# A change to a kernel

A Trainium2 kernel in Tile. Each change is traced through the code before it is run; then its result is given, and at the end why.

## The inputs

From the reference program:

~~~python
D_MODEL = 1024
BATCH = 1
SEQ = 1024
DEPTH = 1
DEC_BATCH = 8
DEC_SEQ = 1
PAST_LEN = 8192
PAGE_SIZE = 128
GDN_HEADS = 4
GDN_HEAD_DIM = 128
GDN_WIDTH = GDN_HEADS * GDN_HEAD_DIM
CONV_W = 4
GDN_CHUNK = 64
S5_WIDTH = D_MODEL - GDN_WIDTH
S5_GROUP = 16
S5_GROUPS = S5_WIDTH // S5_GROUP
S5_STATE = 64
MIX_WIDTH = GDN_WIDTH + S5_WIDTH
D_FF = 4 * D_MODEL
N_PROJ = 3 * GDN_WIDTH + GDN_WIDTH + 2 * GDN_HEADS + S5_WIDTH
DN_ALPHA = (2.0 * DEPTH) ** 0.25
DN_BETA = (8.0 * DEPTH) ** -0.25
NORM_EPS = 1e-6
kernel_name = "hymba_gdn_s5_deepnorm_step"
_first_inputs = setup_inputs
~~~

The reference program's inputs, by name, type and shape:

~~~text
x_prompt: float32 [1, 1024, 1024]
x_sample: float32 [8, 1, 1024]
state_gdn: float32 [1, 8, 4, 128, 128]
state_conv: float32 [1, 8, 3, 1536]
state_ssm_re: float32 [1, 8, 32, 64]
state_ssm_im: float32 [1, 8, 32, 64]
w_in: float32 [1, 1024, 2568]
w_conv: float32 [1, 4, 1536]
gdn_a_log: float32 [1, 4]
gdn_dt_bias: float32 [1, 4]
gdn_norm_w: float32 [1, 128]
s5_a_re: float32 [1, 32, 64]
s5_a_im: float32 [1, 32, 64]
s5_b_re: float32 [1, 32, 64, 16]
s5_b_im: float32 [1, 32, 64, 16]
s5_c_re: float32 [1, 32, 16, 64]
s5_c_im: float32 [1, 32, 16, 64]
s5_d: float32 [1, 512]
s5_log_dt: float32 [1, 32]
w_glu: float32 [1, 512, 512]
b_glu: float32 [1, 512]
w_out: float32 [1, 1024, 1024]
ln1_g: float32 [1, 1024]
ln1_b: float32 [1, 1024]
w_ff1: float32 [1, 1024, 4096]
w_ff2: float32 [1, 4096, 1024]
ln2_g: float32 [1, 1024]
ln2_b: float32 [1, 1024]
~~~

## The kernel

This version passes the check below. Parts that the changes do not touch are left out, as marked.

~~~python
import numpy as np
from contextlib import ExitStack
import concourse.bass as bass
import concourse.bacc as bacc
import concourse.tile as tile
from concourse import mybir
from concourse.bass_utils import run_bass_kernel_spmd
F32 = mybir.dt.float32
F32R = mybir.dt.float32r
AF = mybir.ActivationFunctionType
OP = mybir.AluOpType
PSUM = bass.MemoryType.PSUM
DRAM = bass.MemoryType.DRAM
NT = 1032
NP = 1024
BLK = [(0, 344), (344, 344), (688, 344)]
LBLK = [(0, 256), (256, 256), (768, 264), (512, 256)]
PBLK = [(0, 384), (384, 384), (768, 264)]
ALPHA = float(2.0 ** 0.25)
TWO_PI = 2.0 * np.pi
class Kernel:
    def __init__(self, ctx, tc, a):
        self.ctx, self.tc, self.nc, self.a = ctx, tc, tc.nc, a
        pool = lambda name, bufs, **k: ctx.enter_context(tc.tile_pool(name=name, bufs=bufs, **k))
        self.cp = pool("consts", 1)
        self.wp = pool("weights", 3)
        self.bp = pool("big", 16)
        self.dp = pool("scratch", 1, space=DRAM)
    def const(self, name, shape, src=None, dt=F32):
        t = self.cp.tile(shape, dt, name=name, tag=name)
        if src is not None:
            self.nc.sync.dma_start(t, self.a[src])
        return t
    def big(self, name, dt=F32, pool=None):
        return (pool or self.bp).tile([128, NT], dt, name=name, tag="big")
    def role(self, name, tag, bufs, dt=F32):
        return self.pa.tile([128, NT], dt, name=name, tag=tag, bufs=bufs)
    def cv(self, name, dt=F32):
        return self.role(name, "cv", 2, dt)
    def qk(self, name, dt=F32):
        return self.role(name, "qkv", 12, dt)
    def zt(self, name):
        return self.zp.tile([128, 384], F32, name=name, tag="zt")
    def psum(self, mm, sm, ch=0):
        if getattr(self, "ps_ctx", None):
            self.ps_ctx.close()
        self.ps_ctx = ExitStack()
        p = lambda name, n: self.ps_ctx.enter_context(
            self.tc.tile_pool(name=name, bufs=n, space=PSUM, reuse_waits="tile"))
        self.mm, self.sm = p("mm", mm), p("sm", sm)
        self.ch = p("ch", ch) if ch else None
    def psm(self, name="ps"):
        return self.sm.tile([128, 512], F32, name=name, tag="sm")
    def pch(self, name="pc"):
        return self.ch.tile([128, 512], F32, name=name, tag="ch")
    def tmp(self, name, n, dt=F32, bufs=2, p=128):
        return self.tp.tile([p, n], dt, name=name, tag=name, bufs=bufs)
    def split(self, src, hi, lo, scale=None, lo_eng=None):
        nc = self.nc
        if scale is None:
            nc.scalar.activation(hi, src, AF.Copy)
            (lo_eng or nc.vector).tensor_tensor(lo, src, hi.bitcast(F32), op=OP.subtract)
        else:
            nc.scalar.activation(hi, src, AF.Copy, scale=scale)
            nc.vector.scalar_tensor_tensor(lo, src, scale, hi.bitcast(F32), op0=OP.mult, op1=OP.subtract)
    def load_w(self, src, pool=None, raws=None):
        nc = self.nc
        raw = (raws or self.wp).tile([128, 512], F32, name="wraw", tag="wraw", bufs=2)
        nc.sync.dma_start(raw, src)
        if pool is None:
            hi = self.wp.tile([128, 512], F32R, name="whi", tag="whi")
            lo = self.wp.tile([128, 512], F32R, name="wlo", tag="wlo")
        else:
            hi, lo = pool
        self.split(raw, hi, lo, lo_eng=self.wlo)
        r = lambda z: z.rearrange("p (k m) -> p k m", m=128)
        return r(hi), r(lo)
    def load_w8(self, src):
        return [self.load_w(src[:, 0:512]), self.load_w(src[:, 512:1024])]
    def dense(self, w, mov, c0, n, ps):
        self.dense_k([(w, mov, c0, n, ps)])
    def dense_k(self, units):
        nc = self.nc
        last = 4 * len(units[0][0]) - 1
        for k in range(last + 1):
            for w, mov, c0, n, ps in units:
                hi, lo = w[k // 4]
                mh, ml = mov[k]
                mh, ml = mh[:, c0:c0 + n], ml[:, c0:c0 + n]
                nc.tensor.matmul(ps, hi[:, k % 4, :], mh, start=(k == 0), stop=False)
                nc.tensor.matmul(ps, hi[:, k % 4, :], ml, start=False, stop=False)
                nc.tensor.matmul(ps, lo[:, k % 4, :], mh, start=False, stop=(k == last))
    def mmps(self, n):
        return self.mm.tile([128, 512], F32, name="mm", tag="mm")[:, :n]
    def load_x(self, k):
        raw = self.cv("xraw")
        self.nc.sync.dma_start(raw, self.a["xT"][k])
        hi, lo = self.big("xhi", F32R), self.big("xlo", F32R)
        self.split(raw, hi, lo)
        self.xs.append((hi, lo))
    def setup(self):
        nc = self.nc
        c = self.const
        wba = self.sp.tile([128, 64], F32, name="wba", tag="wba")
        nc.sync.dma_start(wba, self.a["wba"])
        self.ident = c("ident", [128, 128], "ident")
        self.mask32 = c("mask32", [128, 128], "mask32")
        self.maskneg = c("maskneg", [128, 128], "maskneg")
        self.tri = c("tri", [128, 128], "tri")
        self.e16 = c("e16", [16, 8], "e16")
        self.e96 = c("e96", [96, 32], "e96")
        self.wconv = c("wconv", [128, 12, 4], "wconv")
        self.hist = c("hist", [128, 12, 3, 8], "hist")
        self.dtb = c("dtb", [128, 36], "dtb")
        self.alog = c("alog", [128, 36], "alog")
        self.gnw = c("gnw", [128, 1], "gnw")
        self.bglu = c("bglu", [128, 4], "bglu")
        self.lnp = c("lnp", [128, 4, 8], "lnp")
        self.ones = c("ones", [128, 128])
        nc.vector.memset(self.ones, 1.0)
        self.onesd = c("onesd", [128, 128])
        nc.vector.memset(self.onesd, 1.0 / 1024)
        self.mhalf = c("mhalf", [128, 1])
        nc.vector.memset(self.mhalf, -0.5)
        self.phalf = c("phalf", [128, 8])
        nc.vector.memset(self.phalf, 0.5)
        self.sraw = c("sraw", [128, 12, 8])
        self.ncp = c("ncp", [128, 12, 3])
        self.w16h = c("w16h", [128, 8, 16], dt=F32R)
        w3 = wba.rearrange("p (k m) -> p k m", m=8)
        nc.scalar.activation(self.w16h[:, :, 0:8], w3, AF.Copy)
        nc.vector.tensor_tensor(self.w16h[:, :, 8:16], w3, self.w16h[:, :, 0:8].bitcast(F32), op=OP.subtract)
    def ba(self):
        nc = self.nc
        c = self.const
        ab = self.cv("ab")[:16]
        for c0, n in BLK:
            ps = self.mmps(n)[:16]
            for k in range(8):
                for j in range(2):
                    nc.tensor.matmul(ps, self.w16h[:, k, :], self.xs[k][j][:, c0:c0 + n],
                                     start=(k == 0 and j == 0), stop=(k == 7 and j == 1))
            nc.scalar.activation(ab[:, c0:c0 + n], ps, AF.Copy)
        pp = self.psm()
        pt = pp[:, :64].rearrange("p (c v) -> p c v", v=8)
        for i in range(8):
            nc.tensor.matmul(pt[:, i, :], ab[:, 128 * i:128 * i + 128], self.e16, start=True, stop=True)
        nc.tensor.matmul(pp[:8, 64:72], ab[:, 1024:1032], self.e16, start=True, stop=True)
        bl = c("bl", [128, 36])
        al = c("al", [128, 36])
# ... lines 151 to 158 left out
        v.tensor_scalar(bl, bl, -80.0, None, op0=OP.max)
        nc.scalar.activation(bl, bl, AF.Exp, scale=-1.0)
        v.tensor_scalar(bl, bl, 1.0, None, op0=OP.add)
        v.reciprocal(self.beta, bl)
        v.tensor_tensor(al, al, self.dtb, op=OP.add)
        e, d, s, t, p = (c(n, [128, 36]) for n in ("spe", "spd", "sps", "spt", "spp"))
        nc.scalar.activation(d, al, AF.Abs)
        nc.scalar.activation(e, d, AF.Exp, scale=-1.0)
        v.tensor_scalar(d, e, 2.0, None, op0=OP.add)
        v.reciprocal(d, d)
# ... lines 169 to 179 left out
        ps = self.psm()
# ... lines 181 to 190 left out
        self.edl = c("edl", [128, 32])
        v.tensor_tensor(self.edl, ps[:, 32:64], self.gc, op=OP.subtract)
        nc.scalar.activation(self.edl, self.edl, AF.Exp)
        self.s2 = c("s2", [128, 32])
        self.n4 = c("n4", [128, 32])
        self.edec = c("edec", [128, 32])
# ... lines 197 to 199 left out
    def conv_tile(self, t):
        nc = self.nc
        w = self.load_w8(self.a["win"][t])
        raw = self.cv("craw")
        nc.gpsimd.memset(raw[:, 0:3], 0.0)
        for c0, n in BLK:
            ps = self.mmps(n)
            self.dense(w, self.xs, c0, n, ps)
            m = min(n, NP - c0)
            nc.scalar.activation(raw[:, 3 + c0:3 + c0 + m], ps[:, :m], AF.Copy)
            if m < n:
                nc.scalar.activation(self.sraw[:, t, :], ps[:, m:], AF.Copy)
        nc.gpsimd.tensor_scalar(self.ncp[:, t, :], raw[:, 1024:1027], 1.0, None, op0=OP.mult)
        out = self.qk("cx")[:, :NP]
        cw = self.wconv
        nc.scalar.activation(out, raw[:, 0:NP], AF.Copy, scale=cw[:, t, 0:1])
        for j in (1, 2, 3):
            nc.vector.scalar_tensor_tensor(out, raw[:, j:j + NP], cw[:, t, j:j + 1], out, op0=OP.mult, op1=OP.add)
        th = raw[:, 0:NP]
        nc.scalar.activation(th, out, AF.Tanh, scale=0.5)
        nc.scalar.activation(th, th, AF.Identity, bias=self.ones[:, 0:1])
        nc.gpsimd.tensor_tensor(out, th, out, op=OP.mult)
        return out
    def z_tile(self, h):
        nc = self.nc
        w = self.load_w8(self.a["win"][12 + h])
        z = self.big("mixo", pool=self.zpool)
        for c0, n in BLK:
            ps = self.mmps(n)
            self.dense(w, self.xs, c0, n, ps)
            th = self.zt("zt")[:, :n]
            nc.scalar.activation(th, ps, AF.Tanh, scale=0.5)
            nc.vector.scalar_tensor_tensor(z[:, c0:c0 + n], th, 1.0, ps, op0=OP.add, op1=OP.mult)
        return z
    def gdn_prep(self, h, q, k, v, pool):
        nc = self.nc
        V = nc.vector
        uq = []
        for half in range(2):
            p = self.pch()
            for i in range(4):
                c = 4 * half + i
                nc.tensor.transpose(p[:, 128 * i:128 * i + 128], q[:, 128 * c:128 * c + 128], self.ident)
            for i in range(4):
                hc = 8 * h + 4 * half + i
# ... lines 245 to 300 left out
    def gdn_invert(self, uqs):
        nc = self.nc
        V = nc.vector
        du = self.dp.tile([16, 4, 32, 32], F32, name="du", tag="du", bufs=2)
        dy = self.dp.tile([16, 4, 32, 32], F32, name="dy", tag="dy", bufs=2)
        for hi in range(2):
# ... lines 307 to 316 left out
        py = self.cv("py")[:64, :1024]
# ... lines 318 to 320 left out
        pt = self.gp.tile([64, 256], F32, name="pt", tag="pt", bufs=1)
# ... lines 322 to 329 left out
    def gdn_merge(self, uqs, dy):
        nc = self.nc
        V = nc.vector
        lo, up = slice(0, 64), slice(64, 128)
        R = range(2)
        b4 = lambda z: z.rearrange("p (c i) -> p c i", i=128)
        b64 = lambda z: z[:, :256].rearrange("p (c i) -> p c i", i=64)
        for hi in R:
# ... lines 338 to 383 left out
    def gdn_chain(self, heads, qkv, pre, zs):
        nc = self.nc
        V = nc.vector
        S = {h: None for h in heads}
        late = None
        for c in range(8):
# ... lines 390 to 433 left out
            if late:
                late()
            def late(c=c, cs=cs, col=col, o=o):
                p = self.pch()
                for i, h in enumerate(heads):
                    nc.tensor.transpose(p[:, 128 * i:128 * i + 128], o[h], self.ident)
                for i, h in enumerate(heads):
                    V.scalar_tensor_tensor(zs[h][:, cs], p[:, 128 * i:128 * i + 128], self.gnw, zs[h][:, cs],
                                           op0=OP.mult, op1=OP.mult)
# ... lines 443 to 453 left out
    def gdn_sample(self, zs):
        nc = self.nc
        V = nc.vector
        arena = self.qk("arena")
        used = [0]
        def c(name, shape):
            n = int(np.prod(shape[1:]))
            z = arena[:shape[0], used[0]:used[0] + n]
            used[0] += n
            assert used[0] <= NT
            if len(shape) == 3:
                z = z.rearrange("p (a b) -> p a b", b=shape[2])
            if len(shape) == 4:
                z = z.rearrange("p (a b c) -> p a b c", b=shape[2], c=shape[3])
            return z
# ... lines 469 to 480 left out
        nc.scalar.activation(t, y, AF.Tanh, scale=0.5)
# ... lines 482 to 484 left out
        sq = c("ssq_s", [128, 64])
# ... lines 486 to 495 left out
        qk = c("qk_s", [128, 32, 2])
# ... lines 497 to 535 left out
        pv = kq.rearrange("p v r -> p r v")
# ... lines 537 to 540 left out
        V.tensor_tensor(vw, vw, beta, op=OP.mult)
        V.tensor_tensor(o, pv[:, :, 1], eg, op=OP.mult)
        V.tensor_tensor(t32, vw, p2[:, 0:32], op=OP.mult)
        V.tensor_tensor(o, o, t32, op=OP.add)
        V.tensor_tensor(t32, o, o, op=OP.mult)
# ... lines 546 to 562 left out
        rows = self.zp.tile([96, 384], F32R, name="rows", tag="zt")[:, :256]
        nc.scalar.activation(rows, p[:96, 0:256], AF.Copy)
        for s, cs in ((slice(64, 96), slice(0, 128)), (slice(32, 64), slice(128, 256))):
# ... lines 566 to 580 left out
    def s5_params(self):
        nc = self.nc
        V, G = nc.vector, nc.gpsimd
        sp = self.sp
        C = lambda name, shape, src=None: self._s5c(name, shape, src)
# ... lines 586 to 598 left out
        G.tensor_tensor(dt, et, ldt, op=OP.pow)
        V.tensor_tensor(er, are, dt, op=OP.mult)
        V.tensor_scalar(er, er, -87.0, 87.0, op0=OP.max, op1=OP.min)
        G.tensor_tensor(er, et, er, op=OP.pow)
        V.tensor_tensor(x, aim, dt, op=OP.mult)
        MAGIC = 12582912.0
        V.tensor_scalar(y, x, float(1.0 / TWO_PI), MAGIC, op0=OP.mult, op1=OP.add)
        V.tensor_scalar(y, y, MAGIC, None, op0=OP.subtract)
# ... lines 607 to 618 left out
        def renorm(a, b):
            V.tensor_tensor(t1, a, a, op=OP.mult)
            V.tensor_tensor(t2, b, b, op=OP.mult)
            V.tensor_tensor(t1, t1, t2, op=OP.add)
            V.tensor_scalar(m, t1, -0.5, 1.5, op0=OP.mult, op1=OP.add)
            V.tensor_tensor(a, a, m, op=OP.mult)
            V.tensor_tensor(b, b, m, op=OP.mult)
        def cmul(o, a, b, w1, w2, nb=None):
            (orr, oi), (ar, ai), (br, bi) = o, a, b
            V.tensor_tensor(w1, ar, br, op=OP.mult)
            V.tensor_tensor(w2, ai, bi, op=OP.mult)
            V.tensor_tensor(orr, w1, w2, op=OP.subtract)
            V.tensor_tensor(w1, ar, bi, op=OP.mult)
            V.tensor_tensor(w2, ai, br, op=OP.mult)
            V.tensor_tensor(oi, w1, w2, op=OP.add)
# ... lines 634 to 640 left out
        w1, w2 = (sp.tile([128, 32, 16], F32, name="w5", tag="t5", bufs=3) for _ in range(2))
# ... lines 642 to 646 left out
        V.tensor_tensor(self.rho, er, er, op=OP.mult)
        V.tensor_tensor(self.rho, self.rho, self.rho, op=OP.mult)
        V.tensor_tensor(self.rho, self.rho, self.rho, op=OP.mult)
        fr, fi = n("fr"), n("fi")
        V.tensor_tensor(t1, are, are, op=OP.mult)
        V.tensor_tensor(t2, aim, aim, op=OP.mult)
        V.tensor_tensor(t1, t1, t2, op=OP.add)
# ... lines 654 to 657 left out
        V.tensor_tensor(fr, fr, m, op=OP.mult)
        V.tensor_tensor(fi, fi, m, op=OP.mult)
# ... lines 660 to 666 left out
        for tab, cnt in ((self.plo, 16), (self.phi, 8)):
# ... lines 668 to 687 left out
    def _s5c(self, name, shape, src=None):
        t = self.sp.tile(shape, F32, name=name, tag=name, bufs=1)
        if src is not None:
            self.nc.sync.dma_start(t, self.a[src])
        return t
    def stmp(self, name, n):
        return self.sp.tile([128, n], F32, name=name, tag=name, bufs=2)
    def u_tiles(self, ts):
        units, out = [], []
        for t in ts:
            w = self.load_w8(self.a["win"][16 + t])
            for b, (c0, n) in enumerate(BLK):
                units.append((w, self.xs, c0, n, (self.mmps(n) if t == ts[0] else self.psm()[:, :n])))
        return units
    def u_evac(self, ts, units):
        nc = self.nc
        dus = []
        for i, t in enumerate(ts):
            ut = self.cv("ut")
            u3 = ut[:, :NP].rearrange("p (s c) -> p s c", c=128)
            for b, (c0, n) in enumerate(BLK):
                ps = units[3 * i + b][4]
                m = min(n, NP - c0) // 8
                nc.scalar.activation(u3[:, :, 43 * b:43 * b + m], ps[:, :8 * m].rearrange("p (c s) -> p s c", s=8),
                                     AF.Copy)
                if 8 * m < n:
                    nc.scalar.activation(ut[:, NP:NT], ps[:, 8 * m:], AF.Copy)
            du = self.dp.tile([128, NT], F32, name="us", tag="us", bufs=4)
            nc.sync.dma_start(du, ut)
            dus.append(du)
        return dus
    def u_tile(self, t):
        units = self.u_tiles([t])
        for u in units:
            self.dense_k([u])
        return self.u_evac([t], units)[0]
    def s5_part(self, t, du):
        nc = self.nc
        V, G = nc.vector, nc.gpsimd
        sp = self.sp
        g0 = 4 * t
        gs = slice(g0, g0 + 4)
        rows = slice(64 * (t % 2), 64 * (t % 2) + 64)
        sb = lambda name, shape, bufs=1: sp.tile(shape, F32, name=name, tag=name, bufs=bufs)
        U = sb("U", [128, 4, 144], 2)
        G.memset(U[:, :, 0:8], 0.0)
        G.memset(U[:, :, 136:144], 0.0)
        dv = du[rows, 0:NP].rearrange("(g c) (s t) -> s c g t", c=16, t=128)
        ds = du[rows, NP:NT].rearrange("(g c) b -> c g b", c=16)
        for s in range(8):
            nc.sync.dma_start(U[16 * (7 - s):16 * (7 - s) + 16, :, 8:136], dv[s])
        nc.sync.dma_start(U[0:16, :, 0:8], ds)
        nc.sync.dma_start(U[112:128, :, 136:144], ds)
        def load(name, src, sg=None):
            z = sb(name, [128, 4, 16], 2)
            nc.sync.dma_start(z, self.a[src][:, gs, :])
            if sg is not None:
                G.tensor_scalar(z, z, sg, None, op0=OP.mult)
            return z
        B, iB = load("B", "bnat"), load("iB", "bswp", self.sgn)
# ... lines 748 to 751 left out
        w1, w2 = sb("bw1", [128, 4, 16]), sb("bw2", [128, 4, 16])
        fr3, fi3 = (z[:, gs, None].to_broadcast([128, 4, 16]) for z in (self.fr, self.fi))
        V.tensor_tensor(w1, fr3, B, op=OP.mult)
        V.tensor_tensor(w2, fi3, iB, op=OP.mult)
        V.tensor_tensor(Bb, w1, w2, op=OP.add)
        V.tensor_tensor(w1, fr3, iB, op=OP.mult)
        V.tensor_tensor(w2, fi3, B, op=OP.mult)
        V.tensor_tensor(iBb, w1, w2, op=OP.subtract)
        sh = [128, 4, 8, 16]
        lr = lambda a, b: self.lpr[:, gs, a:b, None].to_broadcast([128, 4, b - a, 16])
        li = lambda a, b: self.lpi[:, gs, a:b, None].to_broadcast([128, 4, b - a, 16])
        bc = lambda z, k: z[:, :, None, :].to_broadcast([128, 4, k, 16])
        t5 = lambda: sb("t5", [128, 4, 8, 16], 3)
        nat, tm = t5(), t5()
        V.tensor_tensor(nat, lr(0, 8), bc(Bb, 8), op=OP.mult)
        G.tensor_tensor(tm, li(0, 8), bc(iBb, 8), op=OP.mult)
        V.tensor_tensor(nat, nat, tm, op=OP.add)
# ... lines 769 to 771 left out
        for g in range(4):
            nc.tensor.transpose(p[:, g, :], nat[:, g].rearrange("p k c -> p (k c)"), self.ident)
        nc.scalar.activation(T1, p, AF.Copy)
        nc.scalar.activation(T2[:, :, 0:64], p[:, :, 64:128], AF.Copy)
        nc.scalar.activation(T2[:, :, 64:128], p[:, :, 0:64], AF.Copy, scale=-1.0)
        V1 = sb("V1", [128, 4, 9, 16], 2)
        V2 = sb("V2", [128, 4, 8, 16], 2)
# ... lines 779 to 781 left out
        G.tensor_tensor(tm, li(1, 9), bc(iC, 8), op=OP.mult)
        V.tensor_tensor(V1[:, :, 1:9, :], V1[:, :, 1:9, :], tm, op=OP.subtract)
        tm = t5()
        V.tensor_tensor(V2, lr(1, 9), bc(iC, 8), op=OP.mult)
        G.tensor_tensor(tm, li(1, 9), bc(C0, 8), op=OP.mult)
        V.scalar_tensor_tensor(V2.rearrange("p g k c -> p (g k c)"), V2.rearrange("p g k c -> p (g k c)"), -1.0,
                               tm.rearrange("p g k c -> p (g k c)"), op0=OP.mult, op1=OP.subtract)
        MT = sb("MT", [128, 4, 128], 2)
        G.memset(MT, 0.0)
        kt = sp.tile([16, 4, 128], F32, name="kt", tag="t5", bufs=3)
# ... lines 792 to 797 left out
        for s in range(8):
            nc.sync.dma_start(MT[16 * (7 - s):16 * (7 - s) + 16, :, 16 * s:128], kt[:, :, 0:128 - 16 * s])
        cs, sn = sb("cs", sh), sb("sn", sh)
        hi = lambda i: self.phi[i][:, gs, :, None].to_broadcast(sh)
        lo = lambda i: self.plo[i][:, gs, None, :].to_broadcast(sh)
        tm = t5()
        V.tensor_tensor(cs, hi(0), lo(0), op=OP.mult)
        G.tensor_tensor(tm, hi(1), lo(1), op=OP.mult)
        V.tensor_tensor(cs, cs, tm, op=OP.subtract)
        tm = t5()
        V.tensor_tensor(sn, hi(0), lo(1), op=OP.mult)
        G.tensor_tensor(tm, hi(1), lo(0), op=OP.mult)
        V.tensor_tensor(sn, sn, tm, op=OP.add)
        cs3, sn3 = (z.rearrange("p g a b -> p g (a b)") for z in (cs, sn))
        nc.scalar.activation(self.clast[:, gs], cs3[:, :, 127], AF.Copy)
        nc.scalar.activation(self.slast[:, gs], sn3[:, :, 127], AF.Copy)
        ge = sb("ge", [128, 4, 136])
        hin = []
        for j in range(2):
            h1 = self.psm()[:, :272].rearrange("p (g m) -> p g m", m=136)
            h2 = self.psm()[:, :272].rearrange("p (g m) -> p g m", m=136)
            hin.append((h1, h2))
            for i in range(2):
                g = 2 * j + i
                nc.tensor.matmul(h1[:, i, :], T1[:, g, :], U[:, g, 0:136], start=True, stop=True)
                nc.tensor.matmul(h2[:, i, :], T2[:, g, :], U[:, g, 0:136], start=True, stop=True)
        for j in range(2):
            pr = slice(2 * j, 2 * j + 2)
            h1, h2 = hin[j]
            b1 = self.stmp("s5b1", 256).rearrange("p (g m) -> p g m", m=128)
# ... lines 828 to 833 left out
            for i in range(2):
                g = g0 + 2 * j + i
                V.tensor_tensor_scan(b2[:, i, :], self.rho[:, g:g + 1].to_broadcast([128, 128]), b1[:, i, :], 0.0,
                                     op0=OP.mult, op1=OP.add)
            V.tensor_tensor(Hc[:, :, 1:128], b2[:, :, 0:127], cs3[:, pr, 0:127], op=OP.mult)
# ... lines 839 to 854 left out
    def s5_states(self):
        nc = self.nc
        V = nc.vector
        C = lambda name, shape: self._s5c(name, shape)
        ps = self.psm()
        nc.tensor.matmul(ps[:, 0:32], self.jmat, self.glast, start=True, stop=True)
        V.tensor_tensor(self.slast, ps[:, 0:32], self.slast, op=OP.mult)
        V.tensor_tensor(self.clast, self.glast, self.clast, op=OP.mult)
        V.tensor_tensor(self.clast, self.clast, self.slast, op=OP.add)
        nc.sync.dma_start(self.a["ssm_p"], self.clast)
        w = self.sp.tile([128, 32, 8], F32, name="ssmw", tag="t5", bufs=3)
        ih0 = self.sp.tile([128, 32, 8], F32, name="ih0", tag="t5", bufs=3)
        nc.sync.dma_start(ih0, self.a["h0s"])
        V.tensor_scalar(ih0, ih0, self.sgn, None, op0=OP.mult)
        V.tensor_tensor(w, self.lpr[:, :, 1:2].to_broadcast([128, 32, 8]), self.h0, op=OP.mult)
        V.tensor_tensor(self.hinS, self.hinS, w, op=OP.add)
        V.tensor_tensor(w, self.lpi[:, :, 1:2].to_broadcast([128, 32, 8]), ih0, op=OP.mult)
        V.tensor_tensor(self.hinS, self.hinS, w, op=OP.add)
        nc.sync.dma_start(self.a["ssm_s"], self.hinS)
    def glu(self):
        nc = self.nc
        V = nc.vector
        ys = []
        raws = []
        for t in range(4):
# ... lines 880 to 883 left out
            self.split(raw, hi, lo)
            ys.append((hi, lo))
            raws.append(raw)
        for n_ in range(4):
            w = [self.load_w(self.a["wglu"][n_])]
            for c0, n in PBLK:
                ps = self.mmps(n)
                self.dense(w, ys, c0, n, ps)
                th = self.zt("zt")[:, :n]
                nc.scalar.activation(th, ps, AF.Tanh, scale=0.5, bias=self.bgh[:, n_:n_ + 1])
                rw = raws[n_][:, c0:c0 + n]
                V.scalar_tensor_tensor(rw, th, 1.0, rw, op0=OP.add, op1=OP.mult)
        return raws
    def glu_split(self, raws):
        out = []
        for n_ in range(4):
            new = (lambda m: self.qk(m, F32R), lambda m: self.big(m, F32R, self.gp),
                   lambda m: self.big(m, F32R, self.gp), lambda m: self.cv(m, F32R))[n_]
            hi, lo = new("msh"), new("msl")
            out.append((hi, lo))
            h3, l3 = (z[:, :NP].rearrange("p (c s) -> p c s", s=8) for z in (hi, lo))
            self.split(raws[n_][:, :NP].rearrange("p (s c) -> p c s", c=128), h3, l3, scale=0.5)
            self.split(raws[n_][:, NP:NT], hi[:, NP:NT], lo[:, NP:NT], scale=0.5)
        return out
    def layer_norm(self, acc, c0, n, gi, emit):
        nc = self.nc
        V, G = nc.vector, nc.gpsimd
        cs = slice(c0, c0 + n)
        def tree(items, name):
            s = self.tmp(name, 344)[:, :n]
            s2 = self.tmp(name + "b", 344)[:, :n]
            V.tensor_tensor(s, items[0], items[1], op=OP.add)
            G.tensor_tensor(s2, items[2], items[3], op=OP.add)
            V.tensor_tensor(s, s, items[4], op=OP.add)
            V.tensor_tensor(s, s, items[5], op=OP.add)
            G.tensor_tensor(s2, s2, items[6], op=OP.add)
            V.tensor_tensor(s, s, items[7], op=OP.add)
            V.tensor_tensor(s, s, s2, op=OP.add)
            return s
        s = tree([acc[i][:, cs] for i in range(8)], "lns")
        mean = self.psm()[:, :n]
        nc.tensor.matmul(mean, self.onesd, s, start=True, stop=True)
        ds, sqs = [], None
        s2 = self.tmp("lnq", 344, bufs=1)[:, :n]
        for i in range(8):
            d = acc[i][:, cs]
            V.tensor_tensor(d, d, mean, op=OP.subtract)
            if i == 0:
                nc.scalar.activation(s2, d, AF.Square)
            else:
                sq = self.tmp("lnsq", 344)[:, :n]
                nc.scalar.activation(sq, d, AF.Square)
                (G if i % 2 else V).tensor_tensor(s2, s2, sq, op=OP.add)
            ds.append(d)
        pv = self.psm()
        rs = self.tmp("lnrs", 3)
        nch = (n + 127) // 128
        for j in range(nch):
            m = min(128, n - 128 * j)
            nc.tensor.matmul(pv[:m, j:j + 1], s2[:, 128 * j:128 * j + m], self.onesd[:, 0:1], start=True, stop=True)
            V.tensor_scalar(rs[:m, j:j + 1], pv[:m, j:j + 1], 1e-6, None, op0=OP.add)
            G.tensor_tensor(rs[:m, j:j + 1], rs[:m, j:j + 1], self.mhalf[:m, 0:1], op=OP.pow)
        rb = self.psm()[:, :n]
        for j in range(nch):
            m = min(128, n - 128 * j)
            nc.tensor.transpose(rb[:, 128 * j:128 * j + m], rs[:m, j:j + 1].to_broadcast([m, 128]),
                                self.ident[:m, :m])
        for i in range(8):
            x = self.zt("lnx")[:, :n]
            V.tensor_tensor(x, ds[i], rb, op=OP.mult)
            emit(i, x, self.lnp[:, gi, i:i + 1], self.lnp[:, gi + 1, i:i + 1])
    def run(self):
        nc, tc = self.nc, self.tc
        V, G = nc.vector, nc.gpsimd
        pool = lambda name, bufs, **k: tc.tile_pool(name=name, bufs=bufs, reuse_waits="tile", **k)
        self.pa = self.ctx.enter_context(pool("phase", 1, side="right"))
        self.ysd = self.dp.tile([4, 128, NT], F32, name="ysd", tag="ysd")
        self.xs = []
        self.wlo = nc.gpsimd
        self.psum(3, 5)
        sp_ctx = pool("s5", 1)
        self.sp = sp_ctx.__enter__()
        w = []
        ps = []
        for t in (0, 1):
            w.append([None, None])
        units = []
        w[0][0] = self.load_w(self.a["win"][16][:, 0:512])
        self.load_x(0)
        w[1][0] = self.load_w(self.a["win"][17][:, 0:512])
        for k in (1, 2, 3):
            self.load_x(k)
        w[0][1] = self.load_w(self.a["win"][16][:, 512:1024])
        self.load_x(4)
        w[1][1] = self.load_w(self.a["win"][17][:, 512:1024])
        for k in (5, 6, 7):
            self.load_x(k)
        for t in (0, 1):
            for c0, n in BLK:
                units.append((w[t], self.xs, c0, n, (self.mmps(n) if t == 0 else self.psm()[:, :n])))
        self.setup()
        self.bgh = self.const("bgh", [128, 4])
        V.tensor_scalar(self.bgh, self.bglu, 0.5, None, op0=OP.mult)
        self.jmat = self.const("jmat", [128, 128], "jmat")
        self.s5_params()
        self.dense_k(units)
        dus = self.u_evac((0, 1), units)
        self.ba()
        qkv, zs = {}, {}
        conv = lambda h: [self.conv_tile(4 * p + h) for p in range(3)]
        for t in range(4):
            self.s5_part(2 * t, dus[t])
            if t < 2:
                dus.append(self.u_tile(2 + t))
            self.s5_part(2 * t + 1, dus[t])
            qkv[t] = conv(t)
        self.s5_states()
        sp_ctx.__exit__(None, None, None)
        self.psum(2, 3, 3)
        self.zp = self.ctx.enter_context(pool("common", 4))
        z_ctx = pool("zs", 4)
        self.zpool = z_ctx.__enter__()
        with pool("gdn", 4) as self.gp:
            self.tp = self.gp
            self.y0 = [self.gp.tile([128, 4, 128], F32, name="y0%d" % i, tag="y0%d" % i, bufs=1) for i in range(2)]
# ... lines 1009 to 1025 left out
            self.gdn_chain((2, 3), qkv, pre, zs)
            acc = self.out1(mixs)
        mixo = self.mixo(zs)
        z_ctx.__exit__(None, None, None)
        self.lp = self.ctx.enter_context(pool("big2", 1))
        self.tp = self.lp
        self.wlo = nc.vector
        self.psum(5, 3)
        x1 = self.out2(mixo, acc)
        self.ff(acc, x1)
    def slot(self, name, pool, tag, bufs):
        return pool.tile([128, NT], F32R, name=name, tag=tag, bufs=bufs)
    def x1slot(self, name, which):
        if which == "L":
            return self.slot(name, self.lp, "x1", 6)
        return {"Q": self.qk, "C": self.cv, "B": self.big}[which](name, F32R)
    def mixo(self, zs):
        out = []
        for h in range(4):
            hi, lo = self.big("moh", F32R), self.big("mol", F32R)
            self.split(zs[h], hi, lo, scale=0.5)
            out.append((hi, lo))
        return out
    def out1(self, mixs):
        nc = self.nc
        acc = []
        for n_ in range(8):
            w = [self.load_w(self.a["wout"][1, n_])]
            ac = self.big("acc")
            for c0, n in BLK:
                ps = self.mmps(n)
                self.dense(w, mixs, c0, n, ps)
                xr = self.zt("xr")[:, :n]
                nc.sync.dma_start(xr, self.a["xT"][n_][:, c0:c0 + n])
                nc.vector.scalar_tensor_tensor(ac[:, c0:c0 + n], xr, ALPHA, ps,
                                               op0=OP.mult, op1=OP.add)
            acc.append(ac)
        return acc
    def resident(self, src, slots, raws=None):
        ws = []
        for n_ in range(8):
            z = slots[n_]
            ws.append([self.load_w(src[n_], pool=(z[:, 0:512], z[:, 512:1024]), raws=raws)])
        return ws
    def out2(self, mixo, acc):
        nc = self.nc
        V, G = nc.vector, nc.gpsimd
        ws = self.resident(self.a["wout"][0], [self.qk("wr", F32R) for _ in range(8)])
        x1 = []
        for b, (c0, n) in enumerate(BLK):
            for n_ in range(8):
                ps = self.mmps(n)
                self.dense(ws[n_], mixo, c0, n, ps)
                V.tensor_tensor(acc[n_][:, c0:c0 + n], acc[n_][:, c0:c0 + n], ps, op=OP.add)
            slots = [self.x1slot("x1", w) for w in ("QQQQCC", "LLLLLL", "BBBBBB")[b]]
            xb = [tuple(slots[(2 * k + l) // 3][:, 344 * ((2 * k + l) % 3):344 * ((2 * k + l) % 3) + 344]
                        for l in range(2)) for k in range(8)]
            x1.append(xb)
            def emit(i, x, g, bb):
                hi, lo = xb[i]
                nc.scalar.activation(hi, x, AF.Identity, scale=g, bias=bb)
                nc.scalar.activation(x, x, AF.Identity, scale=g, bias=bb)
                G.tensor_tensor(lo, x, hi.bitcast(F32), op=OP.subtract)
                nc.scalar.activation(acc[i][:, c0:c0 + n], x, AF.Copy, scale=ALPHA)
            self.layer_norm(acc, c0, n, 0, emit)
        return x1
    def ff(self, acc, x1):
        nc = self.nc
        V, G = nc.vector, nc.gpsimd
        cnt = 0
        for gr in range(8):
            hs = []
            if gr == 7:
                ws = self.resident(self.a["wff2"][gr], [self.x1slot("wr", w) for w in "QQQQQQBB"], self.lp)
            for f in range(4):
                w = self.load_w8(self.a["wff1"][4 * gr + f])
                hh, hl = ((self.qk(m, F32R) if cnt % 5 < 4 else self.slot(m, self.lp, "h", 2)) for m in ("hh", "hl"))
                cnt += 1
                hs.append((hh, hl))
                for b, (c0, n) in enumerate(BLK):
                    ps = self.mmps(n)
                    self.dense(w, x1[b], 0, n, ps)
                    r = self.zt("ffr")[:, :n]
                    nc.scalar.activation(r, ps, AF.Relu)
                    h = self.tmp("ffh", 344)[:, :n]
                    G.tensor_tensor(h, r, r, op=OP.mult)
                    nc.scalar.activation(hh[:, c0:c0 + n], h, AF.Copy)
                    V.tensor_tensor(hl[:, c0:c0 + n], h, hh[:, c0:c0 + n].bitcast(F32), op=OP.subtract)
            if gr < 7:
                for n_ in range(8):
                    w = [self.load_w(self.a["wff2"][gr, n_])]
                    for c0, n in BLK:
                        ps = self.mmps(n)
                        self.dense(w, hs, c0, n, ps)
                        V.tensor_tensor(acc[n_][:, c0:c0 + n], acc[n_][:, c0:c0 + n], ps, op=OP.add)
            else:
                gb = [self.x1slot("gb", "L").bitcast(F32)[:, :1024] for _ in range(2)]
                self.psum(2, 6)
                for z, src in zip(gb, ("ln2g", "ln2b")):
                    nc.sync.dma_start(z, self.a[src])
                for c0, n in LBLK:
                    for n_ in range(8):
                        ps = self.mmps(n)
                        self.dense(ws[n_], hs, c0, n, ps)
                        V.tensor_tensor(acc[n_][:, c0:c0 + n], acc[n_][:, c0:c0 + n], ps, op=OP.add)
                    for t0 in range(c0, c0 + n, 128):
                        self.layer_norm_out(acc, t0, min(128, c0 + n - t0), gb)
    def layer_norm_out(self, acc, t0, m, gb):
        nc = self.nc
        V, G = nc.vector, nc.gpsimd
        st = self.tmp("lost", 16, bufs=4)[:m]
        col = lambda i: st[:, i:i + 1]
        ps = [self.psm()[:m] for _ in range(2)]
        for i in range(8):
            nc.tensor.transpose(ps[i // 4][:, 128 * (i % 4):128 * (i % 4) + 128], acc[i][:, t0:t0 + m], self.ident)
        for j in range(2):
            V.tensor_reduce(col(j), ps[j], axis=mybir.AxisListType.X, op=OP.add)
        nmean = col(2)
        V.tensor_scalar(nmean, col(0), col(1), -1.0 / 1024, op0=OP.add, op1=OP.mult)
        for j in range(2):
            nc.scalar.activation(self.tmp("lojunk", 512, bufs=1)[:m], ps[j], AF.Square, bias=nmean,
                                 accum_out=col(3 + j))
        rs, nb = col(5), col(6)
        V.tensor_tensor(rs, col(3), col(4), op=OP.add)
        V.tensor_scalar(rs, rs, 1.0 / 1024, 1e-6, op0=OP.mult, op1=OP.add)
        G.tensor_tensor(rs, rs, self.mhalf[:m], op=OP.pow)
        V.tensor_tensor(nb, nmean, rs, op=OP.mult)
        y = self.x1slot("yt", "B").bitcast(F32)[:m, :1024]
        nc.scalar.activation(y[:, 0:512], ps[0], AF.Identity, scale=rs, bias=nb)
        V.tensor_scalar(y[:, 512:1024], ps[1], rs, nb, op0=OP.mult, op1=OP.add)
        for j in range(2):
            h = slice(512 * j, 512 * j + 512)
            V.tensor_tensor(y[:, h], y[:, h], gb[0][:m, h], op=OP.mult)
            (G, V)[j].tensor_tensor(y[:, h], y[:, h], gb[1][:m, h], op=OP.add)
            nc.sync.dma_start(self.a["y"][t0:t0 + m, h], y[:, h])
def _layout(inp):
    f = lambda n: np.asarray(inp[n])
    o = {}
    x = np.concatenate([f("x_prompt")[0], f("x_sample")[:, 0]], axis=0)
    o["xT"] = x.T.reshape(8, 128, NT)
    w = f("w_in")[0]
    def tiles(w, kt):
        k, n = w.shape
        return w.reshape(k // (128 * kt), kt, 128, n // 128, 128).transpose(0, 3, 2, 1, 4).reshape(
            k // (128 * kt), n // 128, 128, kt * 128)
    o["win"] = tiles(np.concatenate([w[:, :2048], w[:, 2056:]], axis=1), 8)[0]
    o["wba"] = w[:, 2048:2056].reshape(8, 128, 8).transpose(1, 0, 2).reshape(128, 64)
    o["wglu"] = tiles(f("w_glu")[0], 4)[0]
    o["wout"] = tiles(f("w_out")[0], 4)
    o["wff1"] = tiles(f("w_ff1")[0], 8)[0]
    o["wff2"] = tiles(f("w_ff2")[0], 4)
    o["wconv"] = f("w_conv")[0].reshape(4, 12, 128).transpose(2, 1, 0)
    o["hist"] = f("state_conv")[0].reshape(8, 3, 12, 128).transpose(3, 2, 1, 0)
    rep = lambda v: np.broadcast_to(np.concatenate([np.repeat(v, 8), v]), (128, 36))
    o["dtb"] = rep(f("gdn_dt_bias")[0])
    o["alog"] = rep(f("gdn_a_log")[0])
    o["gnw"] = f("gdn_norm_w")[0].reshape(128, 1)
    o["bglu"] = f("b_glu")[0].reshape(4, 128).T
    o["lnp"] = np.stack([f(n)[0].reshape(8, 128).T for n in ("ln1_g", "ln1_b", "ln2_g", "ln2_b")], axis=1)
    o["ln2g"], o["ln2b"] = (np.broadcast_to(f(n)[0], (128, 1024)) for n in ("ln2_g", "ln2_b"))
    o["sgdn"] = f("state_gdn")[0].transpose(1, 2, 0, 3)
    two = lambda p, q: np.concatenate([p, q], axis=0)
    are, aim = f("s5_a_re")[0].T, f("s5_a_im")[0].T
    o["are"], o["aim"] = two(are, are), two(aim, aim)
    o["ldt"] = np.broadcast_to(f("s5_log_dt")[0], (128, 32))
    br, bi = (f(n)[0].transpose(1, 0, 2) for n in ("s5_b_re", "s5_b_im"))
    o["bnat"], o["bswp"] = two(br, bi), two(bi, br)
    cr, ci = (f(n)[0].transpose(2, 0, 1) for n in ("s5_c_re", "s5_c_im"))
    o["cnat"], o["cswp"] = two(cr, ci), two(ci, cr)
    hr, hi = (f(n)[0].transpose(2, 1, 0) for n in ("state_ssm_re", "state_ssm_im"))
    o["h0"], o["h0s"] = two(hr, hi), two(hi, hr)
    d = f("s5_d")[0].reshape(32, 16)
    dsk = np.zeros((16, 32, 16), np.float32)
    dsk[np.arange(16), :, np.arange(16)] = d.T
    o["dsk"] = dsk
    i = np.arange(128)
    o["ident"] = np.eye(128)
    o["tri"] = i[:, None] <= i[None, :]
    o["maskneg"] = np.where(i[:, None] <= i[None, :], 0.0, -200.0)
    o["mask32"] = i[:, None] // 32 < i[None, :] // 32
    o["e16"] = np.concatenate([np.eye(8), np.eye(8)], axis=0)
    o["e96"] = np.concatenate([np.eye(32)] * 3, axis=0)
    o["eye32"] = np.broadcast_to(np.eye(32).reshape(1, 1024), (64, 1024))
    j = np.zeros((128, 128))
    j[np.arange(64, 128), np.arange(64)] = -1.0
    j[np.arange(64), np.arange(64, 128)] = 1.0
    o["jmat"] = j
    return {k: np.ascontiguousarray(v, dtype=np.float32) for k, v in o.items()}
_OUT = {"y": (NT, 1024), "gdn_p": (4, 128, 128), "conv_p": (128, 12, 3), "ssm_p": (128, 32),
        "gdn_s": (4, 128, 8, 128), "conv_s": (128, 12, 3, 8), "ssm_s": (128, 32, 8)}
def build(nc, arrays):
    a = {k: nc.dram_tensor("in_" + k, v.shape, F32, kind="ExternalInput").ap() for k, v in arrays.items()}
    for k, s in _OUT.items():
        a[k] = nc.dram_tensor("out_" + k, s, F32, kind="ExternalOutput").ap()
    with tile.TileContext(nc, schedule_with_timeline_sim=True) as tc:
        with ExitStack() as ctx:
            k = Kernel(ctx, tc, a)
            k.run()
            k.ps_ctx.close()
def finish(r):
    y = np.asarray(r["y"])
    conv_p = np.asarray(r["conv_p"]).transpose(2, 1, 0).reshape(1, 1, 3, 1536)
    conv_s = np.asarray(r["conv_s"]).transpose(3, 2, 1, 0).reshape(1, 8, 3, 1536)
    sp = np.asarray(r["ssm_p"])
    ss = np.asarray(r["ssm_s"])
    c = np.ascontiguousarray
    return (c(y[None, :NP]), c(y[NP:, None]), np.asarray(r["gdn_p"])[None, None], c(conv_p),
            c(sp[:64].T)[None, None], c(sp[64:].T)[None, None],
            c(np.asarray(r["gdn_s"]).transpose(2, 0, 1, 3))[None], c(conv_s),
            c(ss[:64].transpose(2, 1, 0))[None], c(ss[64:].transpose(2, 1, 0))[None])
def kernel(**inputs):
    arrays = _layout(inputs)
    nc = bacc.Bacc("TRN2", target_bir_lowering=False, num_devices=1)
    build(nc, arrays)
    r = run_bass_kernel_spmd(nc, [{"in_" + k: v for k, v in arrays.items()}], core_ids=[0])
    return finish({k: r.results[0]["out_" + k] for k in _OUT})
~~~

## The check

Each version is built for the chip and then run in the instruction-level simulator with its race detector on. The run must end, and the outputs must be finite and agree with the reference within bounds. A version can fail by a data race, a semaphore race, a deadlock, NaN or inf, wrong values, a read of memory that it has not written, or a refusal by the build. The simulator fills memory that was never written with NaN and refuses most reads of bytes that still belong to an earlier tile. Tile gives a tile its slot at its first write; tiles of one tag take their slots in the order in which the code first writes them, while other ready work may be reordered; a deadlock over slots is found when the kernel is built.

## Change 1, to the kernel above

~~~diff
--- before.py
+++ after.py
@@ -14,7 +14,7 @@
 NT = 1032
 NP = 1024
 BLK = [(0, 344), (344, 344), (688, 344)]
-LBLK = [(0, 256), (256, 256), (768, 264), (512, 256)]
+LBLK = [(0, 256), (768, 264), (256, 256), (512, 256)]
 PBLK = [(0, 384), (384, 384), (768, 264)]
 ALPHA = float(2.0 ** 0.25)
 TWO_PI = 2.0 * np.pi
@@ -905,53 +905,54 @@
             self.split(raws[n_][:, :NP].rearrange("p (s c) -> p c s", c=128), h3, l3, scale=0.5)
             self.split(raws[n_][:, NP:NT], hi[:, NP:NT], lo[:, NP:NT], scale=0.5)
         return out
-    def layer_norm(self, acc, c0, n, gi, emit):
+    def layer_norm_x1(self, acc, c0, n, xb):
         nc = self.nc
         V, G = nc.vector, nc.gpsimd
-        cs = slice(c0, c0 + n)
-        def tree(items, name):
+        items = [acc[i][:, c0:c0 + n] for i in range(8)]
+        def total(a, name):
             s = self.tmp(name, 344)[:, :n]
             s2 = self.tmp(name + "b", 344)[:, :n]
-            V.tensor_tensor(s, items[0], items[1], op=OP.add)
-            G.tensor_tensor(s2, items[2], items[3], op=OP.add)
-            V.tensor_tensor(s, s, items[4], op=OP.add)
-            V.tensor_tensor(s, s, items[5], op=OP.add)
-            G.tensor_tensor(s2, s2, items[6], op=OP.add)
-            V.tensor_tensor(s, s, items[7], op=OP.add)
+            V.tensor_tensor(s, a[0], a[1], op=OP.add)
+            G.tensor_tensor(s2, a[2], a[3], op=OP.add)
+            V.tensor_tensor(s, s, a[4], op=OP.add)
+            V.tensor_tensor(s, s, a[5], op=OP.add)
+            G.tensor_tensor(s2, s2, a[6], op=OP.add)
+            V.tensor_tensor(s, s, a[7], op=OP.add)
             V.tensor_tensor(s, s, s2, op=OP.add)
             return s
-        s = tree([acc[i][:, cs] for i in range(8)], "lns")
+        s = total(items, "lns")
         mean = self.psm()[:, :n]
         nc.tensor.matmul(mean, self.onesd, s, start=True, stop=True)
-        ds, sqs = [], None
-        s2 = self.tmp("lnq", 344, bufs=1)[:, :n]
+        sq = [None] * 4
+        acc2 = [self.tmp("lnq%d" % j, 344, bufs=1)[:, :n] for j in range(2)]
         for i in range(8):
-            d = acc[i][:, cs]
+            d = items[i]
             V.tensor_tensor(d, d, mean, op=OP.subtract)
-            if i == 0:
-                nc.scalar.activation(s2, d, AF.Square)
+            if i < 2:
+                nc.scalar.activation(acc2[i], d, AF.Square)
             else:
-                sq = self.tmp("lnsq", 344)[:, :n]
-                nc.scalar.activation(sq, d, AF.Square)
-                (G if i % 2 else V).tensor_tensor(s2, s2, sq, op=OP.add)
-            ds.append(d)
-        pv = self.psm()
-        rs = self.tmp("lnrs", 3)
-        nch = (n + 127) // 128
-        for j in range(nch):
-            m = min(128, n - 128 * j)
-            nc.tensor.matmul(pv[:m, j:j + 1], s2[:, 128 * j:128 * j + m], self.onesd[:, 0:1], start=True, stop=True)
-            V.tensor_scalar(rs[:m, j:j + 1], pv[:m, j:j + 1], 1e-6, None, op0=OP.add)
-            G.tensor_tensor(rs[:m, j:j + 1], rs[:m, j:j + 1], self.mhalf[:m, 0:1], op=OP.pow)
+                q = self.tmp("lnsq", 344, bufs=3)[:, :n]
+                nc.scalar.activation(q, d, AF.Square)
+                (G if i in (2, 4, 6) else V).tensor_tensor(acc2[i % 2], acc2[i % 2], q, op=OP.add)
+        V.tensor_tensor(acc2[1], acc2[1], acc2[0], op=OP.add)
+        m = n // 4
+        pv = self.psm()[:m, 0:4]
+        for j in range(4):
+            nc.tensor.matmul(pv[:, j:j + 1], acc2[1][:, m * j:m * j + m], self.onesd[:, 0:1], start=True, stop=True)
+        rs = self.tmp("lnrs", 4)[:m]
+        V.tensor_scalar(rs, pv, 1e-6, None, op0=OP.add)
+        G.tensor_tensor(rs, rs, self.mhalf[:m].to_broadcast([m, 4]), op=OP.pow)
         rb = self.psm()[:, :n]
-        for j in range(nch):
-            m = min(128, n - 128 * j)
-            nc.tensor.transpose(rb[:, 128 * j:128 * j + m], rs[:m, j:j + 1].to_broadcast([m, 128]),
-                                self.ident[:m, :m])
+        for j in range(4):
+            nc.tensor.transpose(rb[:, m * j:m * j + m], rs[:, j:j + 1].to_broadcast([m, 128]), self.ident[:m, :m])
         for i in range(8):
+            g, b, ab = self.lnp[:, 0, i:i + 1], self.lnp[:, 1, i:i + 1], self.lnab[:, i:i + 1]
             x = self.zt("lnx")[:, :n]
-            V.tensor_tensor(x, ds[i], rb, op=OP.mult)
-            emit(i, x, self.lnp[:, gi, i:i + 1], self.lnp[:, gi + 1, i:i + 1])
+            V.scalar_tensor_tensor(x, items[i], g, rb, op0=OP.mult, op1=OP.mult)
+            hi, lo = xb[i]
+            nc.scalar.activation(hi, x, AF.Identity, bias=b)
+            G.scalar_tensor_tensor(lo, x, b, hi.bitcast(F32), op0=OP.add, op1=OP.subtract)
+            nc.scalar.activation(items[i], x, AF.Identity, scale=ALPHA, bias=ab)
     def run(self):
         nc, tc = self.nc, self.tc
         V, G = nc.vector, nc.gpsimd
@@ -984,6 +985,8 @@
         self.setup()
         self.bgh = self.const("bgh", [128, 4])
         V.tensor_scalar(self.bgh, self.bglu, 0.5, None, op0=OP.mult)
+        self.lnab = self.const("lnab", [128, 8])
+        V.tensor_scalar(self.lnab, self.lnp[:, 1, :], ALPHA, None, op0=OP.mult)
         self.jmat = self.const("jmat", [128, 128], "jmat")
         self.s5_params()
         self.dense_k(units)
@@ -1081,13 +1084,7 @@
             xb = [tuple(slots[(2 * k + l) // 3][:, 344 * ((2 * k + l) % 3):344 * ((2 * k + l) % 3) + 344]
                         for l in range(2)) for k in range(8)]
             x1.append(xb)
-            def emit(i, x, g, bb):
-                hi, lo = xb[i]
-                nc.scalar.activation(hi, x, AF.Identity, scale=g, bias=bb)
-                nc.scalar.activation(x, x, AF.Identity, scale=g, bias=bb)
-                G.tensor_tensor(lo, x, hi.bitcast(F32), op=OP.subtract)
-                nc.scalar.activation(acc[i][:, c0:c0 + n], x, AF.Copy, scale=ALPHA)
-            self.layer_norm(acc, c0, n, 0, emit)
+            self.layer_norm_x1(acc, c0, n, xb)
         return x1
     def ff(self, acc, x1):
         nc = self.nc
@@ -1155,7 +1152,7 @@
         V.tensor_scalar(y[:, 512:1024], ps[1], rs, nb, op0=OP.mult, op1=OP.add)
         for j in range(2):
             h = slice(512 * j, 512 * j + 512)
-            V.tensor_tensor(y[:, h], y[:, h], gb[0][:m, h], op=OP.mult)
+            (G, V)[j].tensor_tensor(y[:, h], y[:, h], gb[0][:m, h], op=OP.mult)
             (G, V)[j].tensor_tensor(y[:, h], y[:, h], gb[1][:m, h], op=OP.add)
             nc.sync.dma_start(self.a["y"][t0:t0 + m, h], y[:, h])
 def _layout(inp):
~~~

### Trace

1. The hunks in order.
 - `LBLK`: the 264-wide block moves from third to second place; it is read only in `ff` at `gr == 7`.
 - `layer_norm` becomes `layer_norm_x1(acc, c0, n, xb)`. The tags are `lns`, `lnsb`, `lnq0`, `lnq1` (one buffer each), `lnsq` (now three) and `lnrs` (now 4 columns). Three `psm` tiles are used: `mean`, `pv`, `rb`. Column chunks change from 128 to `m = n // 4`, and the `emit` work is inlined.
 - `run`: a new const `lnab`, [128, 8], made from `self.lnp[:, 1, :]`.
 - `out2`: `emit` goes and `layer_norm_x1(acc, c0, n, xb)` is called.
 - `layer_norm_out`: the multiply by `gb[0]` for j = 0 moves from V to G.

2. `LBLK`. Does the new order still cover every column once? (0,256), (768,264), (256,256), (512,256) gives 0..255, 768..1031, 256..511, 512..767, which is all 1032. For the second block `range(768, 1032, 128)` gives 768, 896 and 1024, with m = 128, 128, 8. The last uses `ps[:8]`, `st[:8]` and `gb[0][:8, h]`, and the store goes to `a["y"][1024:1032]`. Each block runs all eight `dense` and adds into `acc` over its own columns before its transposes, so no block needs another's columns.

3. Can the order starve a `big` slot? At `gr == 7` the 16 slots hold 8 `acc`, 6 `x1` from "BBBBBB" and 2 `wr`. The `yt` tiles need slots of `x1`, whose last readers are the `wff1` matmuls of f = 3, b = 2. Those precede every block of `LBLK` and depend on none of them. The nine `yt` tiles then rotate, each freed by its two stores. No cycle arises.

4. Chunking. All three `BLK` widths are 344, so m = 86 and 4·86 = 344 exactly. For j = 0 the stationary is `acc2[1][:, 0:86]`, for j = 2 it is 172:258, for j = 3 it is 258:344. The product with `onesd[:, 0:1]` is [86, 1], matching `pv[:, j:j + 1]`. No tail column is lost.

5. Four matmuls with `start=True` write four columns of one bank. Does a later one spoil an earlier column? The Trainium skill's PSUM page says that such a matmul clears bits, not data, over the zero region. Each column is a complete single-matmul group with no later accumulation, so columns 0..2 keep their values. `V.tensor_scalar(rs, pv, 1e-6, ...)` reads exactly `[:86, 0:4]`, all four written, and Tile orders that read behind all four because it tracks accesses.

6. `rs` is `self.tmp("lnrs", 4)[:m]`, [86, 4]. V writes it whole; G raises it to `self.mhalf[:m].to_broadcast([m, 4])`. Shapes agree, `mhalf` is -0.5 from its memset in `setup`, and G touches only SBUF. Then `nc.tensor.transpose(rb[:, m * j:m * j + m], rs[:, j:j + 1].to_broadcast([m, 128]), self.ident[:m, :m])`: an [86, 128] input times an 86×86 identity gives [128, 86]. Offsets are 0, 86, 172, 258 floats, up to 344 of the 512-float bank. Elements are fp32, so the two-slot pairing of narrow transposes does not arise. `rb` is fully written.

7. Square sum. i = 0 writes `acc2[0]`, i = 1 writes `acc2[1]`, both whole by ScalarE. i = 2 puts q in the first `lnsq` buffer and G adds it to `acc2[0]`; i = 3: V adds to `acc2[1]`; i = 4 G; i = 5 takes an `lnsq` buffer again once its reader is done; i = 6 G; i = 7 V. Even terms sit in `acc2[0]`, odd in `acc2[1]`, and `V.tensor_tensor(acc2[1], acc2[1], acc2[0], op=OP.add)` joins all eight. The list `sq` is unused. In the next 344-block `lnq0` and `lnq1` are retaken once the join and the four matmuls have read them; nothing in the next block holds those back.

8. PSUM slots. `psum(5, 3)` gives 3 `sm` buffers; one call takes `mean`, `pv`, `rb`. Block 1's `mean` waits for block 0's subtracts, which need only that `mean`; `pv` and `rb` follow alike. The count of live tiles is met by three.

9. Arithmetic. Formerly the affine result was g·d·r + b, split into hi and lo, with `acc` = ALPHA times it. Now x = (d·g)·rb; hi = round(x + b); lo = (x + b) − hi; `acc` = ALPHA·x + `lnab`. Is the bias row right? `lnp` stacks ln1_g, ln1_b, ln2_g, ln2_b, so index 1 is ln1_b and `lnab` = ALPHA·ln1_b. The indices 0 and 1 match the former `gi = 0`. In-place `items[i]` is last read by V's product, which yields x, and ScalarE reads x before overwriting: the chain through x orders it.

10. Operand legality. `V.scalar_tensor_tensor(x, items[i], g, rb, ...)` has one PSUM tensor input, within the one-PSUM-input rule. The ACTIVATEs take [128, 1] SBUF biases. `G.scalar_tensor_tensor(lo, x, b, hi.bitcast(F32), op0=OP.add, op1=OP.subtract)` is new for G: every other printed `scalar_tensor_tensor` is on V. Operands are all SBUF, partition 0 start, 344 wide, and both ops are ordinary arithmetic. The Trainium skill says only that GpSimd cannot touch PSUM and runs elementwise work slowly; it does not say whether this form exists there. A refusal stays possible, but no printed line shows one.

11. `lnab` and first writes. `setup` issues the `lnp` load before `V.tensor_scalar(self.lnab, ...)`, and the read waits on that DMA. `lnab` is read much later in `out2`. The name and tag are unique among printed consts.

12. Space at the `big2` phase, per partition in bytes with 32-byte padding.
 - `weights`: 3·2048·2 + 2·2048 = 16384. `big`: 16·4128 = 66048. `phase`: 14·4128 = 57792. `zt`: 6144.
 - `big2`: x1 24768, h 8256, wraw 4096, lns and lnsb 5504, lnq0 and lnq1 2752, lnsq 4128, lnrs 64, ffh 2752, lost 256, lojunk 2048; together 54624, up 2752 from before.
 - Printed consts, `lnab` included: 8416.
 The total is 209408 against about 208 KiB, or about 212800, leaving about 3400. Consts in the left-out lines of `ba`, such as `beta` and `gc`, cost 128 to 160 each, so more than twenty would be needed to overflow. Left-out lines of `s5_params` and `gdn_prep` could add others and are not guessed at. On the printed lines it fits.

13. `layer_norm_out`: `y[:, 0:512]` is written by ScalarE, multiplied and added by G, stored; the other half stays on V. All operands are SBUF, and the halves are disjoint. G's successive multiply and add act on the same partitions, and Tile adds the needed wait in any case.

14. Weighing. Indices, sums, slots and bank use agree, and the affine rewrite is algebraically the same with only rounding differences. The riskiest new access is `G.scalar_tensor_tensor`, all in SBUF, with `hi` written first by `nc.scalar.activation(hi, x, AF.Identity, bias=b)`. The second risk is the margin of about 3400 bytes. Either would appear as a build refusal. The forecast is that the version passes.

Verdict before the run: it passes the check (chance of passing: 83 in 100).

### Result

The version was refused by the build.

~~~text
ValueError: I-6929: Engine Pool is invalid for TensorScalarPtr instruction. Must be DVE. A scalar_tensor_tensor runs only on the Vector engine (DVE), and the compiler refuses the program. Use nc.vector.scalar_tensor_tensor
  line 1220, in build: k.run()
  line 1037, in run: x1 = self.out2(mixo, acc)
  line 1087, in out2: self.layer_norm_x1(acc, c0, n, xb)
  line 954, in layer_norm_x1: G.scalar_tensor_tensor(lo, x, b, hi.bitcast(F32), op0=OP.add, op1=OP.subtract)
~~~

## Trying a fix

The message refuses a TensorScalarPtr instruction on engine Pool: a `scalar_tensor_tensor` runs only on the Vector engine. Its last frame is line 954, the `G.scalar_tensor_tensor(lo, x, b, hi.bitcast(F32), ...)` that the change added, with G bound to `nc.gpsimd`. Step 10 named this line as a risk but did not settle it. The version before used `G.tensor_tensor` here, because `x` already held the bias. A repair has to form (x + b) - hi on a legal engine and leave `x` unbiased for the ALPHA activation. Issuing the same instruction on V does both without a new tile. Every other printed `scalar_tensor_tensor` is on V, `nc.vector` included, and `split` passes `lo_eng` only a `tensor_tensor`, so no other printed place needs mending.

~~~diff
--- before.py
+++ after.py
@@ -952,5 +952,5 @@
             hi, lo = xb[i]
             nc.scalar.activation(hi, x, AF.Identity, bias=b)
-            G.scalar_tensor_tensor(lo, x, b, hi.bitcast(F32), op0=OP.add, op1=OP.subtract)
+            V.scalar_tensor_tensor(lo, x, b, hi.bitcast(F32), op0=OP.add, op1=OP.subtract)
             nc.scalar.activation(items[i], x, AF.Identity, scale=ALPHA, bias=ab)
     def run(self):
~~~

The operands are all in SBUF, start at partition 0 and are 344 wide, and `conv_tile` already uses this form on V with a [128, 1] scalar. The arithmetic and the tile count stay as they were. V now waits for ScalarE's `hi` in each of the eight rounds, which closes no cycle, since `hi` needs only `x`. The refusal came before any space was assigned, so the margin of about 3400 bytes in step 12 remains the main hidden risk. A pass is likely. Chance of passing: 88 in 100.

The patched version passed the check.

The pass confirms that moving this one instruction to V clears the refusal and that no second fault stood behind it in the check, the space margin included; the patched version was not run on a chip. The patch cures the fault for the check. It gives up G's share of the low-part work, now on V. Another repair would let ScalarE add the bias to `x`, keep a plain `tensor_tensor` on G and drop `bias=ab` from the last activation. So the sentence before the run that a repair has to leave `x` unbiased was too strict; that holds only while the last activation keeps `bias=ab`.

## Why change 1 failed

The deciding rule comes from the build's message: a `scalar_tensor_tensor` belongs to the Vector engine alone, wherever its operands lie. Shapes, slots and values play no part. Before the change, `emit` kept these lines legal: ScalarE finished `x` with scale and bias, and G did only a two-tensor subtract. Folding the bias add into G's instruction altered its kind.

On a chip. The build refuses this version, so no program exists and nothing reaches a chip.

The trace in hindsight. Step 10 went wrong. It quoted the exact line, noted that "every other printed `scalar_tensor_tensor` is on V", and still passed it on "ordinary arithmetic" and SBUF operands. It said that a refusal stays possible, yet the forecast took legal operands as enough for the instruction to be legal on that engine. Step 14 then ranked the line as the riskiest access but closed it by who writes `hi`, which says nothing about the engine.

The printed code carried a hint, not a proof: in the passing kernel G issues only `tensor_tensor`, `tensor_scalar` and `memset` on the printed lines.

Step 12's count of the change holds: in `big2`, `lnq0` and `lnq1` for `lnq` add 1376 bytes and the third `lnsq` adds 1376, which gives the 2752, and the 32 of `lnab` are in its sum of the consts. The patched version adds no tile, and its pass shows that space was not the matter.

To carry over. When a change puts an instruction of a new kind on an engine, whether it moves the instruction there or, as here, folds an add into a subtract that the engine already ran, check that the engine accepts that instruction at all, apart from whether its operands lie in legal memory.
